# A change to a kernel

A Trainium2 kernel in raw Bass. Each change is traced through the code before it is run; then its result is given, and at the end why.

## The inputs

From the reference program:

~~~python
D_MODEL = 1024
BATCH = 1
SEQ = 512
DEPTH = 1
N_HEADS = 8
HEAD_DIM = 64
N_KV_GROUPS = 2
HEADS_PER_GROUP = N_HEADS // N_KV_GROUPS
ATTN_WIDTH = N_HEADS * HEAD_DIM
KV_WIDTH = N_KV_GROUPS * HEAD_DIM
CMP_BLOCK = 32
CMP_STRIDE = 16
CMP_HIDDEN = 128
SEL_BLOCK = 64
SEL_TOP = 16
WINDOW = 512
Q_CHUNK = 64
FORCE_BONUS = 1.0e4
NEG_INF = -1.0e30
CONV_CH = 512
CONV_WIDTH = 31
FFN_DIM = 2816
FFN_CONV_WIDTH = 3
NORM_EPS = 1e-6
IN_SIZES = (ATTN_WIDTH, KV_WIDTH, KV_WIDTH, KV_WIDTH, KV_WIDTH, KV_WIDTH, KV_WIDTH,
            3 * N_HEADS, 2 * CONV_CH, 2 * D_MODEL)
N_IN = sum(IN_SIZES)
DEPTH_2 = 2
GRID_W = 64
Q_BLOCK = 128
EPS = 1e-6
ROPE_THETA = 10000.0
A_HEADS = 8
A_KV_HEADS = 2
A_GROUPS = A_HEADS // A_KV_HEADS
A_Q = A_HEADS * HEAD_DIM
A_KV = A_KV_HEADS * HEAD_DIM
A_OUT = A_Q
B_HEADS = 8
B_NOPE = 64
B_ROPE = 32
B_V = 64
B_Q_LORA = 256
B_KV_LORA = 128
B_OUT = B_HEADS * B_V
C_HEADS = 16
C_KV_HEADS = 4
C_GROUPS = C_HEADS // C_KV_HEADS
WINDOW_2 = 128
def setup_inputs(seed=0):
    out = dict(first_inputs(seed))
    for name, value in second_inputs(seed + 1).items():
        if name != "x":
            out[name + "_2"] = value
    return out
def setup_inputs(seed=0):
    import zlib
    import numpy as np
    out = dict(_drawn_inputs(seed))
    spreads = {}
    factors = {'cmp_pe_k': 8.0,
     'cmp_pe_v': 2.926,
     'conv_dw_b': 3.756,
     'conv_ln_g': 2.813,
     'conv_ln_b': 7.92,
     'ffn_dw_b': 4.115,
     'norm_w_2': 8.0,
     'ada_b_2': 4.52,
     'a_q_norm_2': 8.0,
     'a_k_norm_2': 8.0,
     'b_q_lora_norm_2': 8.0,
     'b_kv_lora_norm_2': 8.0,
     'b_w_uq_2': 3.18,
     'b_w_uk_2': 3.374,
     'c_sink_2': 8.0,
     'final_norm_2': 2.842}
    for name, (base, spread) in spreads.items():
        noise = np.random.default_rng([zlib.crc32(name.encode()), seed]).standard_normal(out[name].shape)
        drawn = base * np.exp(spread * noise) if base else spread * noise
        out[name] = __import__('jax').numpy.asarray(drawn.astype(out[name].dtype))
    for name, factor in factors.items():
        out[name] = (out[name] * factor).astype(out[name].dtype)
    return out
~~~

## The kernel

This version passes the check below. Parts that the changes do not touch are left out, as marked.

~~~python
from contextlib import ExitStack
import numpy as np
import concourse.bass as bass
from concourse import mybir
F32 = mybir.dt.float32
F32R = mybir.dt.float32r
I32 = mybir.dt.int32
ACT = mybir.ActivationFunctionType
ALU = mybir.AluOpType
AX_X = mybir.AxisListType.X
P = 128
T = 512
TT = T // P
D = 1024
DC = D // P
# ... lines 16 to 25 left out
FFN = 2816
FC = FFN // P
# ... lines 28 to 31 left out
UNITS = (
# ... lines 33 to 50 left out
UNIT = {u: n for n, u in enumerate(UNITS)}
NU = len(UNITS)
WS = 5
# ... lines 54 to 68 left out
AB_FILL = [("ega", 3), ("egb", 0), ("egb", 1), ("egb", 2), ("egb", 3)]
# ... lines 70 to 75 left out
    a = p // 4 * 8 + p % 4
    return a, a + 4
def c_slope(h):
# ... lines 79 to 84 stand in the diff
def fa_first(i):
    return (i - 20) // 2 if 20 <= i < 36 and i % 2 == 0 else None
def ada_late(i):
# ... lines 88 to 92 left out
    def up(self, key, by=1):
        self.n += by
        self.found[(self.name, key)] = self.n
        return self.sem, by
    def at(self, key):
        return self.sem, self.known.get((self.name, key), 1)
class Banks:
    def __init__(self, tiles, signals, known, found):
        self.tiles, self.signals, self.known, self.found = tiles, signals, known, found
        self.last, self.turn = {}, {}
    def take(self, pe, pool, key):
        n = self.turn.get(pool, 0)
        self.turn[pool] = n + 1
        b = pool[n % len(pool)]
        if b in self.last:
            name, step = self.known.get(("freed", self.last[b]), ("sq_ready", "x"))
            pe.wait_ge(*self.signals[name].at(step))
        self.last[b] = key
        self.found[("bank", key)] = b
        return self.tiles[b]
    def of(self, key):
        return self.tiles[self.known.get(("bank", key), 0)]
    def freed(self, key, signal, step):
        self.found[("freed", key)] = (signal.name, step)
LIN, SC, TR, OB = (0, 1), (2, 3), (4, 5), (6, 7)
WIDE = LIN + SC
H_BANKS = (6, 7)
UP, CACT = (0, 1, 2, 3, 6, 7), (4, 5)
N_FILL, N_S, N_O = (0,), (1, 2), (3, 6)
EOUT_BANKS = (0, 1, 2)
AB_FILL_BANK, AB_S, AB_O = (0,), (1, 2), (3, 6)
C_FILL, C_S, C_T, C_O, C_R = (0, 3), (1, 2), (4, 5), (6,), (7,)
def program(nc, d, out, known):
    found = {}
    ctx = ExitStack()
    with ctx:
        def sb(name, cols, dt=F32):
            return ctx.enter_context(nc.sbuf_tensor(name, [P] + list(cols), dt))
# ... lines 131 to 134 left out
        bank = Banks([ctx.enter_context(nc.psum_tensor(f"bank{b}", [P, 512], F32)) for b in range(8)],
                     signals, known, found)
# ... lines 137 to 140 left out
        with nc.sbuf_tensor("first", [P, 16 * T], F32) as first_use:
            pass
        ysplit = sb("ysplit", [16, T], F32R)
        z = first_use[:, 8 * T:8 * T + CC * ZW].rearrange("p (c t) -> p c t", c=CC)
        ctap = first_use[:, 8 * T + CC * ZW:8 * T + CC * ZW + CC * TAPS].rearrange("p (c n) -> p c n", c=CC)
        def yhi(k):
            return ysplit[:, k // 4 * 8 + k % 4, :]
        def ylo(k):
            return ysplit[:, k // 4 * 8 + 4 + k % 4, :]
        whi = sb("whi", [WS, D], F32R)
        with nc.sbuf_tensor("raw", [P, WS, D], F32) as raw:
            pass
        wlo = sb("wlo", [WS, D], F32R)
        ident, ones = sb("ident", [P]), sb("ones", [2])
        cols = sb("cols", [NCOLS])
        stat = sb("stat", [24, 16])
        nmax, rsum, rinv = sb("nmax", [192]), sb("rsum", [192]), sb("rinv", [192])
        XB, AB = DC * T, 18048
        xbuf = sb("xbuf", [XB])
        with nc.sbuf_tensor("arena", [P, AB], F32) as arena:
# ... lines 161 to 167 stand in the diff
        xT = xbuf[:].rearrange("p (c t) -> p c t", c=DC)
        place = [0]
        def area(n, at=None):
            if at is not None:
                place[0] = at
            a = place[0]
            place[0] += n
            assert place[0] <= AB, place[0]
            return arena[:, a:a + n]
        def col(name, i=0, n=1):
            return cols[:, COLS[name][0] + i:COLS[name][0] + i + n]
# ... lines 179 to 188 left out
        tail = place[0]
# ... lines 190 to 195 left out
        hs = sb("hs", [2, T])
# ... lines 197 to 219 left out
        modc, modp = sb("modc", [2, 3 * DC]), sb("modp", [2, 3 * DC])
        sq_sum = {"n2": arena[:, tail + T:tail + 2 * T], "f": ua[:, 0, :], "e": ua[:, 1, :]}
        statf = stat[:].rearrange("p a b -> p (a b)")
        EY, EV = 256, 296
        def st40(at):
            return statf[:, at:at + 40]
        ecq = chunks(arena[:, 10 * T:12 * T], 2)
        area(NR, 0)
# ... lines 228 to 233 stand in the diff
        abt = area(4 * T).rearrange("p (s h n) -> p s h n", s=2, h=2)
        zero = area(T)
        eq = chunks(arena[:, ab_at:ab_at + 4 * T], 4)
# ... lines 237 to 239 left out
        late = first_use[:, 8 * T:16 * T]
        cosA, sinA = late[:, 0:T], late[:, T:2 * T]
        uq = late[:, 2 * T:2 * T + 1536].rearrange("p (k h m) -> p k h m", k=2, h=8)
        uk, uv = late[:, 2 * T + 1536:3 * T + 1536], late[:, 3 * T + 1536:4 * T + 1536]
        cosT = late[:, 7 * T:8 * T]
        vB = chunks(h_use[:, 0:4 * T], 4)
# ... lines 246 to 251 stand in the diff
        otmp = chunks(area(2 * T), 2)
        osgr = area(T)
        p3 = area(3 * 2 * 3 * P).rearrange("p (s h n) -> p s h n", s=3, h=2)
# ... lines 255 to 263 left out
        gn, fgn = sb("gn", [2, DC]), sb("fgn", [DC])
# ... lines 265 to 268 left out
        unit_done = signal("unit_done")
        pe_did = signal("pe_did")
# ... lines 271 to 274 left out
        act_did = signal("act_did")
# ... lines 276 to 278 left out
        dve_did = signal("dve_did")
# ... lines 280 to 289 left out
        tabload = signal("tabload")
# ... lines 291 to 310 left out
        def _(pe):
            mm = nc.tensor.matmul
            def h_parts(k):
# ... lines 314 to 320 stand in the diff
                def piece(k):
                    if k == 0:
                        pe.wait_ge(w_split.sem, u + 1)
                        state["b"] = bank.take(pe, pool, (name, i))
                    if first:
                        pe.wait_ge(*first(k))
                    b = state["b"]
                    hi, lo = src(k)
                    for part, (w, x) in enumerate(((whi, hi), (whi, lo), (wlo, hi))):
# ... lines 330 to 340 stand in the diff
                for tt in range(TT):
                    m = nc.tensor.transpose(b[:, tt * P:(tt + 1) * P], src[:, tt * P:(tt + 1) * P], ident[:, :])
                m.then_inc(*pe_did.up((name, i, "T")))
            def sums(name, c, n, src=None, ready=None, pool=TR):
                pe.wait_ge(*(ready(c) if ready else sq_ready.at((name, c))))
                if c == 0:
                    bank.take(pe, pool, (name, "sum"))
                b = bank.tiles[found[("bank", (name, "sum"))]]
                x = src[:, c, :] if src is not None else sqt[:, known.get(("sqslot", (name, c)), 0), :]
                for tt in range(TT):
                    m = mm(b[:, tt:tt + 1], x[:, tt * P:(tt + 1) * P], ones[:, 0:1],
                           start=(c == 0 and tt == 0), stop=(c == n - 1), skip_group_check=True)
                m.then_inc(*pe_did.up((name, "sum", c)))
# ... lines 354 to 366 left out
            def sums_once(name, pool=TR):
                b = bank.take(pe, pool, (name, "sum"))
                sums_of(name, b).then_inc(*pe_did.up((name, "sum")))
            def spread(name, c0, pool=TR, at=0):
                pe.wait_ge(*dve_did.at((name, "stat")))
                b = bank.take(pe, pool, (name, "spread"))
                for tt in range(TT):
                    m = mm(b[:, tt * P:(tt + 1) * P], stat[:, c0, at + tt:at + tt + 1].to_broadcast([P, P]),
                           ident[:, :], start=True, stop=True)
                m.then_inc(*pe_did.up((name, "spread")))
            def norm(name, c0=0):
                stats(name, DC)
                spread(name, c0)
# ... lines 380 to 402 left out
            def n_values(s):
# ... lines 404 to 407 left out
                b = bank.tiles[found[("bank", ("O", "N", s // TT))]]
                for kt in range(qt + 1):
                    for half in range(2):
                        m = mm(b[64 * half:64 * half + 64, qt * P:(qt + 1) * P],
                               vtok[:, kt, br * P + half * HD:br * P + half * HD + HD],
                               npt[:, s % 2, half, kt * P:(kt + 1) * P], start=(kt == 0), stop=(kt == qt),
                               skip_group_check=True)
# ... lines 415 to 483 left out
            for i in range(n + 4):
# ... lines 485 to 492 left out
                if i % TT == 0:
                    part = unit(*(("ga", i // TT) if i < n else ("gb", 0)), inline=False, pool=N_FILL)
# ... lines 495 to 516 left out
            for i in range(DC):
# ... lines 518 to 529 left out
                m.then_inc(*unit_done.up(u))
            for i in range(DC):
                unit("wout", i, first=(lambda k: dve_did.at(("m", k))) if i == 0 else None)
            for i in range(2 * FC):
                part = unit("up", i, src=y_parts, first=(lambda k: dve_did.at(("n2lo", k))) if i == 0 else None,
                            inline=False, pool=UP)
# ... lines 536 to 541 left out
            def down_block(i, n):
                b = bank.tiles[n]
                u = UNIT[("down", i)]
                hi, lo = h_parts(i % DC)
# ... lines 546 to 551 left out
            for i in range(FC):
# ... lines 553 to 555 left out
                for n in (2, 3, 6, 7, 4, 5, 1, 0) if i < LATE else ():
                    if i == 0:
                        bank.take(pe, (n,), ("down", n))
                    m = down_block(i, n)
# ... lines 560 to 566 stand in the diff
            for n in range(DC):
                for i in range(LATE, FC):
                    m = down_block(i, n)
                    if n == DC - 1:
# ... lines 571 to 579 stand in the diff
                    bank.take(pe, TR, ("qk", "sum"))
                b = bank.tiles[found[("bank", ("qk", "sum"))]]
                for tt in range(TT):
                    m = mm(b[:, tt * 10 + 2 * c:tt * 10 + 2 * c + 2],
# ... lines 584 to 598 stand in the diff
            head_sums(4)
            spread("ckv", 11)
            unit("ega", 0)
            pe.wait_ge(*dve_did.at(("qk", "stat")))
            b = bank.take(pe, TR, ("qk", "spread"))
# ... lines 604 to 608 left out
            m.then_inc(*pe_did.up(("qk", "spread")))
# ... lines 610 to 636 left out
            def ab_values(s):
# ... lines 638 to 641 left out
                b = bank.tiles[found[("bank", ("O", "AB", p))]]
                for kt in range(TT):
                    for half in range(2):
                        v = ev[:, kt, half * HD:half * HD + HD] if p < 4 \
                            else vB[:, kt, (2 * p - 8 + half) * HD:(2 * p - 7 + half) * HD]
                        m = mm(b[64 * half:64 * half + 64, qt * P:(qt + 1) * P], v,
                               abt[:, s % 2, half, kt * P:(kt + 1) * P], start=(kt == 0), stop=(kt == TT - 1),
                               skip_group_check=True)
# ... lines 650 to 659 left out
            def values_b(tt):
                if tt == 0:
                    pe.wait_ge(*dve_did.at("ckv"))
# ... lines 663 to 680 left out
            for i in range(n + 4):
# ... lines 682 to 695 left out
                if i < 2 * len(AB_FILL):
                    if i % 2 == 0:
                        part = unit(*AB_FILL[i // 2], inline=False, pool=AB_FILL_BANK)
                    for k in range(4):
                        part(i % 2 * 4 + k)
                for j, k0, k1 in EOUT_FIRST.get(i, ()):
                    if k0 == 0:
                        eout[j] = unit("eout", j, src=e_parts, first=lambda k: dve_did.at(("ey", k)), inline=False,
                                       pool=EOUT_BANKS)
                    for k in range(k0, k1):
                        eout[j](k)
            for j in range(len(eout)):
# ... lines 708 to 717 stand in the diff
                unit("ov", i)
            turn_unit("ov", 0, otmp[:, 0, :])
            unit("og", 0)
# ... lines 721 to 740 left out
            def c_values(i):
# ... lines 742 to 749 left out
                for kt in (qt - 1,) if qt < TT - 1 else (qt - 1, qt):
                    q0 = max(kt - 1, 0)
                    nq = min(kt + 1, TT - 1) - q0 + 1
                    for half in range(2):
                        g = p // 4 * 2 + half
                        m = mm(b[64 * half:64 * half + 64, q0 * P:(q0 + nq) * P], ov[:, kt, g * HD:(g + 1) * HD],
                               pt_c(p, half, kt, q0 - kt + 1, nq), start=(kt == 0), stop=(kt == TT - 1),
                               skip_group_check=True)
# ... lines 758 to 771 left out
            for i in range(n + 4):
                if i < n:
                    c_scores(i)
                if i < n - TT:
                    part = unit("og", i // TT + 1, inline=False, pool=C_FILL) if i % TT == 0 else part
# ... lines 777 to 816 left out
        def _(sp):
            for c in range(DC):
                sp.dma_start(xT[:, c, :], d["xT"][c]).then_inc(*xload[c].up(0, 16))
            sp.dma_start(cols[:, :], d["cols"]).then_inc(*loaded.up("cols", 16))
            def load(turn, s, wait):
                if wait:
                    sp.wait_ge(unit_done.sem, turn * WS + (s + 1 - WS))
                u = turn * WS + s
                src = d["w"][bass.ds(u, 1)] if wait else d["w"][u:u + 1]
                sp.dma_start(raw[:, s, :], src.rearrange("a p n -> (a p) n")).then_inc(landed[s].sem, 16)
# ... lines 827 to 833 left out
            for i in range(DC):
                sp.wait_ge(*dve_did.at(("res", i)))
                sp.dma_start(out[i], xT[:, i, :]).then_inc(*stored.up(i, 16))
            sp.wait_ge(*stored.at(DC - 1))
        @block.scalar
        def _(act):
            A = nc.scalar.activation
            sqn = [0]
            def square(name, c, src, ready, scale=1.0):
                s = sqn[0] % 2
                if sqn[0] >= 2:
                    act.wait_ge(*sqkeys[sqn[0] - 2])
                found[("sqslot", (name, c))] = s
                if name in sq_sum and c == DC - 1:
                    sqkeys.append(pe_did.at(("fe" if name in "fe" else name, "sum")))
                elif name in sq_sum:
                    sqkeys.append(dve_did.at((name, "acc", c)))
                else:
                    sqkeys.append(pe_did.at((name, "sum", c)))
                sqn[0] += 1
                if ready is not None:
                    act.wait_ge(*ready)
                A(sqt[:, s, :], src, ACT.Square, scale=scale).then_inc(*sq_ready.up((name, c)))
            sqkeys = []
            def root(name, n=TT):
# ... lines 859 to 866 stand in the diff
                    else:
                        A(hhi[:, c, :], h_bank(c), ACT.Identity, bias=shift(c))\
                            .then_inc(*act_did.up((name, "hhi", c)))
            for c in range(DC):
                square("n1", c, xT[:, c, :], xload[c].at(0))
# ... lines 872 to 879 left out
            act.wait_ge(*dve_did.at(("n1", "hs", DC - 1)))
            act.dma_start(w1v, d["w1"][1].rearrange("p (j m) -> p j m", m=P)).then_inc(*w1v_load.up(("w1", 1), 16))
            for c in range(CC):
                act.wait_ge(*unit_done.at(UNIT[("conv", 2 * c + 1)]))
# ... lines 884 to 888 left out
            def q_evac(i):
                act.wait_ge(*unit_done.at(UNIT[("q", i)]))
                A(qkr[:, i, :], bank.of(("q", i))[:, :], ACT.Copy, scale=col("qsn", i))\
                    .then_inc(*act_did.up(("q", i)))
            for i in K_ORDER:
                act.wait_ge(*unit_done.at(UNIT[("k", i)]))
# ... lines 895 to 898 left out
            for i in range(4):
                if i == 2:
                    act.wait_ge(*dve_did.at("cubic"))
                    A(gel[:, 0, 256:256 + 4 * NCP], gel[:, 0, 128:128 + 4 * NCP], ACT.Tanh,
                      scale=0.7978845608028654).then_inc(*act_did.up("gelu"))
                if i == 3:
                    q_evac(0)
                if i < 3:
                    act.wait_ge(*unit_done.at(UNIT[("tok", i)]))
                    A(tokbuf(i), bank.of(("tok", i))[:, :], ACT.Copy).then_inc(*act_did.up(("tok", i, "copy")))
# ... lines 909 to 1008 left out
            for i in range(DC):
                act.wait_ge(*dve_did.at(("m", i)))
                act.dma_start(xT[:, i, :], d["xT"][i]).then_inc(*xload[i].up(1, 16))
            act.dma_start(cact, d["c"]).then_inc(*c_load.up("c", 16))
            for i in range(DC):
                square("n2", i, xT[:, i, :], dve_did.at(("x1", i)))
                A(yhi(i), xT[:, i, :], ACT.Copy, scale=col("n2g", i)).then_inc(*act_did.up(("n2hi", i)))
            act.wait_ge(*c_load.at("c"))
            A(ada[:, 0, :], cact, ACT.Tanh, scale=0.5).then_inc(*act_did.up("cact"))
            act.wait_ge(*pe_did.at(("n2", "spread")))
            A(spread2, bank.of(("n2", "spread"))[:, :], ACT.Copy).then_inc(*act_did.up("spread2"))
            bank.freed(("n2", "spread"), act_did, "spread2")
            def ffn_conv(i):
# ... lines 1022 to 1024 left out
                A(ua[:, i % 4, :], bank.of(("up", i))[:, :], ACT.Identity,
                  scale=col("ffw", order_up(i) * 3 + 2), bias=col("ffb", order_up(i)))\
# ... lines 1027 to 1031 left out
            def fa_high(i):
                if i >= DC:
                    act.wait_ge(*unit_done.at(UNIT[("down", i - DC)]))
                act.wait_ge(*dve_did.at(("fs", i)))
                A(hhi[:, i % DC, :], fa[:, i, :], ACT.Copy, scale=0.5).then_inc(*act_did.up(("fhi", i)))
# ... lines 1037 to 1052 left out
            ffn_tanh(FC - 1)
            ada_load(ADA_UP + 1)
            for i in range(DC, FC):
                fa_high(i)
                for j in ada_late(i):
# ... lines 1058 to 1071 stand in the diff
            def square_unit(name, i, key, c):
                act.wait_ge(*unit_done.at(UNIT[(name, i)]))
                square(key, c, bank.of((name, i))[:, :], None)
            def tok_evac(name, i, dst):
                act.wait_ge(*pe_did.at((name, i, "T")))
                A(dst, bank.of((name, i, "T"))[:, :].rearrange("p (t n) -> p t n", t=TT), ACT.Copy)\
                    .then_inc(*act_did.up((name, i)))
                bank.freed((name, i, "T"), act_did, (name, i))
            def squared(name, i, key, c, dst, scale):
                act.wait_ge(*unit_done.at(UNIT[(name, i)]))
# ... lines 1082 to 1089 stand in the diff
            for i in range(4):
                squared("eq", i, "qk", i, eq[:, i, :], col("qn"))
            squared("ek", 0, "qk", 4, ek[:, :], col("kn"))
            evac("ev", 0, evtmp, key=("ev", 0, "copy"))
            bank.freed(("ev", 0), act_did, ("ev", 0, "copy"))
            def gate_tanh(name, i):
                act.wait_ge(*unit_done.at(UNIT[(name, i)]))
                A(esg[:, i + (4 if name == "egb" else 0), :], bank.of((name, i))[:, :], ACT.Tanh, scale=0.5)\
                    .then_inc(*act_did.up((name, i)))
            def q_high(c):
                act.wait_ge(*dve_did.at(("eq", c)))
                A(qkr[:, c, :], eq[:, c, :], ACT.Copy).then_inc(*act_did.up(("eqhi", c)))
# ... lines 1102 to 1108 left out
            A(qkr[:, 8, :], ek, ACT.Copy).then_inc(*act_did.up("ekhi"))
            gate_tanh("ega", 1)
            gate_tanh("ega", 2)
            def ab_exp(s):
                p, qt = ab_steps[s]
                for half in range(2):
                    x = n_col(p, half, qt)
                    act.wait_ge(*sm_ready.at(("AB", s)))
                    A(abp[:, s % 3, half, :], abp[:, s % 3, half, :], ACT.Exp, bias=nmax[:, x:x + 1],
                      scale=ab_scale(p, half, qt), accum_out=rsum[:, x:x + 1]).then_inc(*p_ready.up(("AB", s, half)))
# ... lines 1119 to 1126 left out
            def prep_copy(name, i, dst, rows):
                act.wait_ge(*pe_did.at((name, i)))
                A(dst, bank.of((name, i))[0:rows, :], ACT.Copy).then_inc(*act_did.up((name, i)))
                bank.freed((name, i), act_did, (name, i))
            n = len(ab_steps)
            for i in range(n + 7):
# ... lines 1133 to 1147 left out
                if i >= 8 and (i - 8) % TT == 0:
                    p = (i - 8) // TT
                    act.wait_ge(*dve_did.at(("AB", "y", p)))
# ... lines 1151 to 1162 stand in the diff
                evac("ov", i, otmp[:, i, :], key=("ov", i, "copy"))
                bank.freed(("ov", i), act_did, ("ov", i, "copy"))
            for i in range(2):
                tok_evac("ov", i, ov[:, :, i * P:(i + 1) * P])
            def og_evac(i):
                act.wait_ge(*unit_done.at(UNIT[("og", i)]))
                if i >= 3:
                    act.wait_ge(*dve_did.at(("C", "sgr", i - 3)))
                A(osg[:, i % 3, :], bank.of(("og", i))[:, :], ACT.Tanh, scale=0.5).then_inc(*act_did.up(("og", i)))
            def c_exp(i):
                p, qt = c_steps[i]
                w = c_window(qt)[1] * P
                for half in range(2):
                    x = c_col(p, half, qt)
                    act.wait_ge(*sm_ready.at(("C", i, half)))
                    A(p3[:, i % 3, half, 0:w], p3[:, i % 3, half, 0:w], ACT.Exp, bias=nmax[:, x:x + 1],
                      scale=-1.0, accum_out=rsum[:, x:x + 1]).then_inc(*p_ready.up(("C", i, half)))
# ... lines 1180 to 1190 left out
            for i in range(n + 5):
# ... lines 1192 to 1202 left out
                if i >= 8 and (i - 8) % TT == 0:
                    p = (i - 8) // TT
                    act.wait_ge(*dve_did.at(("C", "y", p)))
                    A(yhi(p), otmp[:, p % 2, :], ACT.Copy, scale=0.5).then_inc(*act_did.up(("C", "yhi", p)))
# ... lines 1207 to 1210 left out
        def _(dve):
            V = nc.vector
            def link(ins):
                ins.then_inc(*dve_did.up(("link", dve_did.n)))
                dve.wait_ge(dve_did.sem, dve_did.n)
# ... lines 1216 to 1219 left out
            def inverse_root(y, b, n, key=None):
                v, t = b[:, 128:128 + n], b[:, 192:192 + n]
                if key in ROOTS:
                    V.reciprocal(t, v).then_inc(*dve_did.up((key, "square")))
# ... lines 1224 to 1230 left out
            def rstd(name, c0, scale):
                b = bank.of((name, "sum"))
                link(V.tensor_scalar(b[:, 128:128 + TT], b[:, 0:TT], scale, EPS, ALU.mult, ALU.add))
                inverse_root(stat[:, c0, 0:TT], b, TT, name)
                bank.freed((name, "sum"), dve_did, ("link", dve_did.n - 1))
                found[("dve_did", (name, "stat"))] = dve_did.n
            def add_square(name, c):
                x = sqt[:, known.get(("sqslot", (name, c)), 0), :]
                dve.wait_ge(*sq_ready.at((name, c)))
                if c:
                    dve.wait_ge(*dve_did.at((name, "acc", c - 1)))
# ... lines 1242 to 1251 stand in the diff
                        V.scalar_tensor_tensor(h_bank(c), src(c), gain(c), b[:, :], ALU.mult, ALU.mult)\
                            .then_inc(*dve_did.up((name, "hs", c)))
                        if c == DC - 1:
                            bank.freed((name, "spread"), dve_did, (name, "hs", c))
                    if c >= 1:
                        k = c - 1
                        dve.wait_ge(*act_did.at((name, "hhi", k)))
                        if shift is None:
                            V.tensor_tensor(hlo[:, k, :], h_bank(k), hhi[:, k, :].bitcast(F32),
                                            ALU.subtract).then_inc(*dve_did.up((name, "h", k)))
                        else:
# ... lines 1263 to 1268 stand in the diff
                h_split(name, src, gain, shift)
            link(V.memset(z[:, :, 0:TAPS - 1], 0.0))
            dve.wait_ge(*loaded.at("cols"))
            link(V.tensor_scalar(ctap, col("dww", 0, CC * TAPS).rearrange("p (c n) -> p c n", c=CC), 0.5, None,
                                 ALU.mult))
            norm("n1", lambda c: col("n1g", c))
# ... lines 1275 to 1393 left out
                    V.tensor_tensor_reduce(np_[:, s % 3, half, 0:L], bank.of(("S", "N", s, half))[:, 0:L],
                                           dist[:, T - L:T], -n_slope(i + 4 * half), 3.0e38, ALU.add, ALU.min,
                                           nmax[:, x:x + 1]).then_inc(*sm_ready.up(("N", s, half)))
# ... lines 1397 to 1404 left out
            def n_out(p):
# ... lines 1406 to 1408 left out
                dst = nacc(i) if b == 0 else hs[:, 0, :]
# ... lines 1410 to 1551 left out
            def fa_low(i):
                dve.wait_ge(*act_did.at(("fhi", i)))
                V.scalar_tensor_tensor(hlo[:, i % DC, :], fa[:, i, :], 0.5, hhi[:, i % DC, :].bitcast(F32),
                                       ALU.mult, ALU.subtract).then_inc(*dve_did.up(("fa", i)))
            def ffn_scale(i):
                dve.wait_ge(*unit_done.at(UNIT[("up", i)]))
# ... lines 1558 to 1590 left out
            def modulation():
                dve.wait_ge(*dve_did.at(("ada", 6 * DC - 1)))
                mod = modc[:].rearrange("p l c -> p (l c)")
                link(V.tensor_tensor(mod, mod, col("adab", 0, 6 * DC), ALU.add))
                link(V.tensor_tensor(mod, mod, modp[:].rearrange("p l c -> p (l c)"), ALU.add))
                for layer in range(2):
# ... lines 1597 to 1602 stand in the diff
                fa_low(i)
                for j in ada_late(i):
                    ada_unit(j)
            for i in range(DC):
                if i < DC - 1:
                    dve.wait_ge(*pe_did.at(("down", i)))
                else:
                    dve.wait_ge(*unit_done.at(UNIT[("down", FC - 1)]))
                V.tensor_tensor(xT[:, i, :], xT[:, i, :], bank.of(("down", i))[:, :], ALU.add)\
# ... lines 1612 to 1619 stand in the diff
                dve.wait_ge(*pe_did.at((name, "spread")))
                for c in range(DC):
                    V.scalar_tensor_tensor(xT[:, c, :], xT[:, c, :], gain(c), bank.of((name, "spread"))[:, :],
                                           ALU.mult, ALU.mult).then_inc(*dve_did.up((key, c)))
                bank.freed((name, "spread"), dve_did, (key, DC - 1))
            dve.wait_ge(*pe_did.at(("fe", "sum")))
            b = bank.of(("fe", "sum"))
            v, w = b[:, 128:128 + 2 * TT], stat[:, 2, 0:TT]
            link(V.tensor_scalar(v[:, 0:TT], b[:, 0:TT], 1.0 / D, EPS, ALU.mult, ALU.add))
            link(V.tensor_scalar(w, v[:, 0:TT], EPS * D, None, ALU.mult))
            link(V.tensor_tensor(w, b[:, TT:2 * TT], w, ALU.add))
            link(V.tensor_scalar(v[:, TT:2 * TT], w, 1.0 / D, None, ALU.mult))
            inverse_root(stat[:, 0, 0:2 * TT], b, 2 * TT, "fe")
# ... lines 1633 to 1639 stand in the diff
                                       ALU.mult, ALU.mult).then_inc(*dve_did.up(("xn", c)))
            bank.freed(("f", "spread"), dve_did, ("xn", DC - 1))
            def rope(x, t, cos, sin, last):
# ... lines 1643 to 1647 left out
            dve.wait_ge(*pe_did.at(("cq", "sum", 1)))
            rstd("cq", 8, 1.0 / 256)
            link(V.tensor_scalar(stat[:, 9, 0:TT], stat[:, 8, 0:TT], 96.0 ** -0.5, None, ALU.mult))
            dve.wait_ge(*pe_did.at(("ckv", "sum", 0)))
            rstd("ckv", 11, 1.0 / P)
            dve.wait_ge(*tabload.at("all"))
# ... lines 1654 to 1656 left out
            dve.wait_ge(*pe_did.at(("qk", "sum", 4)))
# ... lines 1658 to 1662 left out
            dve.wait_ge(*pe_did.at(("ckv", "spread")))
            V.tensor_tensor(eckv[:, :], eckv[:, :], bank.of(("ckv", "spread"))[:, :], ALU.mult)\
                .then_inc(*dve_did.up("ckv"))
            bank.freed(("ckv", "spread"), dve_did, "ckv")
            dve.wait_ge(*act_did.at(("ek", 0)))
            dve.wait_ge(*pe_did.at(("qk", "spread")))
# ... lines 1669 to 1682 left out
            V.tensor_tensor(qkr[:, 9, :], ek, qkr[:, 8, :].bitcast(F32), ALU.subtract).then_inc(*dve_did.up("eklo"))
# ... lines 1684 to 1694 left out
                    link(V.tensor_tensor_reduce(abp[:, s % 3, half, :], bank.of(("S", "AB", s, half))[:, :], zero, 1.0,
                                                -3.0e38, ALU.add, ALU.max, nmax[:, x + half:x + half + 1]))
# ... lines 1697 to 1716 left out
                V.tensor_tensor(sgr, bank.of(("AB", "R", p))[:, :], esg[:, p, :], ALU.mult)\
# ... lines 1718 to 1727 left out
            for i in range(n + 7):
# ... lines 1729 to 1744 left out
                if i >= 9 and (i - 9) % TT == 0:
                    p = (i - 9) // TT
                    hi, lo = (yhi(p), ylo(p)) if p < 4 else (qkr[:, p - 4, :], qkr[:, p, :])
                    dve.wait_ge(*act_did.at(("AB", "yhi", p)))
                    V.scalar_tensor_tensor(lo, sqt[:, p % 2, :], 0.5, hi.bitcast(F32), ALU.mult, ALU.subtract)\
                        .then_inc(*dve_did.up(("ey", p)))
            def residual(name, i, layer, key):
                dve.wait_ge(*unit_done.at(UNIT[(name, i)]))
                V.scalar_tensor_tensor(xT[:, i, :], bank.of((name, i))[:, :], modc[:, layer, 2 * DC + i:2 * DC + i + 1],
                                       xT[:, i, :], ALU.mult, ALU.add).then_inc(*dve_did.up((key, i)))
                bank.freed((name, i), dve_did, (key, i))
# ... lines 1756 to 1763 stand in the diff
                V.scalar_tensor_tensor(lo, bank.of((name, i))[:, :], scale, hi.bitcast(F32), ALU.mult, ALU.subtract)\
                    .then_inc(*dve_did.up((name + "lo", i)))
                bank.freed((name, i), dve_did, (name + "lo", i))
            for i in range(DC):
                low("oq", i, yhi(i), ylo(i), col("qsc", i))
# ... lines 1769 to 1779 left out
                    V.tensor_tensor_reduce(p3[:, i % 3, half, 0:nk * P], bank.of(("S", i, half))[:, 0:nk * P],
                                           distC[:, j0:j0 + nk * P], -c_slope(h), nsink[:, h:h + 1],
                                           ALU.add, ALU.min, nmax[:, x:x + 1])\
# ... lines 1783 to 1790 left out
                V.tensor_copy(pt_cols(p, 1, qt), bank.of(("T", i, 1))[:, 0:nk * P].rearrange("p (k n) -> p k n", k=nk))\
# ... lines 1792 to 1845 left out
def kernel(**inputs):
# ... lines 1847 to 1851 left out
        return np.concatenate(blocks, axis=1)
    w_in = a["w_in"][0]
    at = np.cumsum([0, 512, 128, 128, 128, 128, 128, 128, 24, 1024, 2048])
    col = lambda w, start, n=P: w[:, start:start + n]
    pair = lambda w, start, h0, h1: cat(col(w, start + h0 * HD, HD), col(w, start + h1 * HD, HD))
    up, down = a["ffn_w_up"][0], a["ffn_w_down"][0]
# ... lines 1858 to 1941 left out
    cosA, sinA = np.cos(angA), np.sin(angA) * sign
    cosT, sinT = np.cos(angT), np.sin(angT) * sign
# ... lines 1944 to 1961 left out
~~~

## The check

Each version is built for the chip and then run in the instruction-level simulator with its race detector on. The run must end, and the outputs must be finite and agree with the reference within bounds. A version can fail by a data race, a semaphore race, a deadlock, NaN or inf, wrong values, a read of memory that it has not written, or a refusal by the build. The simulator fills memory that was never written with NaN and refuses most reads of bytes that still belong to an earlier tile.

## Change 1, to the kernel above

~~~diff
--- before.py
+++ after.py
@@ -79,6 +79,8 @@
     return 2.0 ** (-8.0 * (h + 1) / C_HEADS)
 def order_up(i):
     return i // 2 + (i % 2) * FC
+RAW_BANKS, BIAS_BANK = (0, 1, 2), (3,)
+RAW_E, RAW_O = (("ecq", 0), ("ecq", 1), ("eckv", 0)), (("oq", 0), ("oq", 1), ("oq", 2))
 ROOTS = ("n1", "fe", "o", "z")
 ADA_AT = 4
 ADA_UP = 2 * FC - ADA_AT
@@ -161,7 +163,7 @@
             pass
         NR = 12 * T + 4 * NCP
         split_r = sb("split_r", [NR], F32R)
-        sb("arena_rest", [AB - NR])
+        arena_r = sb("arena_rest", [AB - NR], F32R)
         okr = split_r[:, 0:4 * T].rearrange("p (c t) -> p c t", c=4)
         qkr = split_r[:, 0:12 * T].rearrange("p (c t) -> p c t", c=12)
         kcmp = split_r[:, 12 * T:NR].rearrange("p (c n) -> p c n", c=2)
@@ -228,6 +230,7 @@
         ev = area(TT * P).rearrange("p (t n) -> p t n", t=TT)
         eckv, ekr = area(T), area(T)
         sinT = area(T)
+        esg_at = place[0]
         esg = chunks(area(8 * T), 8)
         ab_at = place[0]
         abp = area(6 * T).rearrange("p (s h n) -> p s h n", s=3, h=2)
@@ -246,6 +249,13 @@
         QF = [h_use[:, 4 * T:5 * T], h_use[:, 5 * T:6 * T], arena[:, 8 * T:9 * T], arena[:, 9 * T:10 * T]]
         KF = [h_use[:, 6 * T:7 * T], h_use[:, 7 * T:8 * T], cosA, sinA]
         sgr, ropet = hs[:, 0, :], hs[:, 1, :]
+        rsb = hs[:, 0, :]
+        shr = sb("shr", [2, DC, 2], F32R)
+        rawb = statf[:, 340:346]
+        def raw_e(k):
+            return yhi(k), ylo(k)
+        def raw_o(k):
+            return ysplit[:, 8 + k, :], arena_r[:, esg_at - NR + k * T:esg_at - NR + (k + 1) * T]
         area(4 * T, 0)
         ov = area(TT * 256).rearrange("p (t n) -> p t n", t=TT)
         osg = chunks(area(3 * T), 3)
@@ -314,7 +324,7 @@
                 return hhi[:, k, :], hlo[:, k, :]
             def y_parts(k):
                 return yhi(k), ylo(k)
-            def unit(name, i, src=h_parts, first=None, inline=True, pool=WIDE):
+            def unit(name, i, src=h_parts, first=None, inline=True, pool=WIDE, tail=None):
                 u = UNIT[(name, i)]
                 s = u % WS
                 state = {}
@@ -330,11 +340,31 @@
                         m = mm(b[:, :], w[:, s, k * P:(k + 1) * P], x,
                                start=(k == 0 and part == 0), stop=(k == DC - 1 and part == 2))
                     if k == DC - 1:
+                        if tail:
+                            m = tail(s)
                         m.then_inc(*unit_done.up(u))
                 if inline:
                     for k in range(DC):
                         piece(k)
                 return piece
+            def bias(tag, layer, j, s):
+                b = bank.take(pe, BIAS_BANK, (tag, "bias", j))
+                for k in range(DC):
+                    for w in (whi, wlo):
+                        m = mm(b[:, 0:2], w[:, s, k * P:(k + 1) * P], shr[:, layer, k, :],
+                               start=(k == 0 and w is whi), stop=(k == DC - 1 and w is wlo), skip_group_check=True)
+                return m
+            def raw_units(tag, layer, units, src, sums_, spread_):
+                def after_first(s):
+                    sums_()
+                    return bias(tag, layer, 0, s)
+                unit(*units[0], src=src, first=lambda k: dve_did.at((tag, "rlo", k)), pool=RAW_BANKS, tail=after_first)
+                part = unit(*units[1], src=src, inline=False, pool=RAW_BANKS, tail=lambda s: bias(tag, layer, 1, s))
+                for k in range(DC):
+                    part(k)
+                    if k == 3:
+                        spread_()
+                unit(*units[2], src=src, pool=RAW_BANKS, tail=lambda s: bias(tag, layer, 2, s))
             def turn_unit(name, i, src):
                 pe.wait_ge(*act_did.at((name, i, "copy")))
                 b = bank.take(pe, TR, (name, i, "T"))
@@ -560,7 +590,7 @@
                 if i < LATE:
                     m.then_inc(*unit_done.up(u))
             def double_sums():
-                b = bank.take(pe, (0,), ("fe", "sum"))
+                b = bank.take(pe, TR, ("fe", "sum"))
                 for half, name in enumerate(("f", "e")):
                     m = sums_of(name, b, half * TT)
                 m.then_inc(*pe_did.up(("fe", "sum")))
@@ -571,9 +601,6 @@
                         m.then_inc(*unit_done.up(UNIT[("down", i)]))
                     elif i == FC - 1:
                         m.then_inc(*pe_did.up(("down", n)))
-            double_sums()
-            spread("e", 0, at=TT)
-            spread("f", 0)
             def head_sums(c):
                 pe.wait_ge(*sq_ready.at(("qk", c)))
                 if c == 0:
@@ -584,15 +611,15 @@
                            sqt[:, known.get(("sqslot", ("qk", c)), 0), tt * P:(tt + 1) * P], sel2[:, :],
                            start=(c == 0 and tt == 0), stop=(c == 4), skip_group_check=True)
                 m.then_inc(*pe_did.up(("qk", "sum", c)))
-            unit("ecq", 0, first=lambda k: dve_did.at(("e", "h", k)))
-            unit("ecq", 1)
+            raw_units("e", 0, RAW_E, raw_e, double_sums, lambda: spread("e", 0, at=TT))
+            spread("f", 0)
+            unit("ekr", 0, first=lambda k: dve_did.at(("e", "h", k)), pool=BIAS_BANK)
             sums("cq", 0, 2)
-            unit("eckv", 0)
             sums("cq", 1, 2)
-            unit("ekr", 0)
-            sums("ckv", 0, 1)
             for c in range(5):
                 unit(*(("eq", c) if c < 4 else ("ek", 0)))
+                if c == 0:
+                    sums("ckv", 0, 1)
                 if c:
                     head_sums(c - 1)
             unit("ev", 0)
@@ -708,10 +735,9 @@
                 eout[j](DC - 1)
             for i in range(len(eout), DC):
                 unit("eout", i, src=e_parts)
-            sums_once("o")
-            spread("o", 0)
-            for i in range(DC):
-                unit("oq", i, first=(lambda k: dve_did.at(("o", "h", k))) if i == 0 else None)
+            raw_units("o", 1, RAW_O, raw_o, lambda: sums_once("o"), lambda: spread("o", 0))
+            for i in range(len(RAW_O), DC):
+                unit("oq", i, first=(lambda k: dve_did.at(("o", "h", k))) if i == len(RAW_O) else None)
             for i in range(2):
                 unit("ok", i)
             for i in range(2):
@@ -859,8 +885,19 @@
                 b = bank.of((name, "sum"))
                 act.wait_ge(*dve_did.at((name, "square")))
                 A(stat[:, 0, 0:n], b[:, 192:192 + n], ACT.Sqrt).then_inc(*act_did.up((name, "root")))
-            def h_high(name, n=DC, shift=None):
-                for c in range(n):
+            def raw_high(tag, c, src, gain, ready):
+                act.wait_ge(*ready)
+                A(src(c)[0], xT[:, c, :], ACT.Copy, scale=gain).then_inc(*act_did.up((tag, "rhi", c)))
+            def rms_copy(tag):
+                act.wait_ge(*pe_did.at((tag, "spread")))
+                A(rsb, bank.of((tag, "spread"))[:, :], ACT.Copy).then_inc(*act_did.up((tag, "rsb")))
+            def raw_add(unit_, x):
+                act.wait_ge(*dve_did.at((*unit_, "scaled")))
+                b = bank.of(unit_)[:, :]
+                A(b, b, ACT.Identity, bias=rawb[:, x:x + 1]).then_inc(*act_did.up((*unit_, "added")))
+                act.wait_ge(*act_did.at((*unit_, "added")))
+            def h_high(name, first=0, n=DC, shift=None):
+                for c in range(first, n):
                     act.wait_ge(*dve_did.at((name, "hs", c)))
                     if shift is None:
                         A(hhi[:, c, :], h_bank(c), ACT.Copy).then_inc(*act_did.up((name, "hhi", c)))
@@ -1058,14 +1095,11 @@
                     if j + 2 < 6 * DC:
                         ada_load(j + 2)
             for i in range(DC):
-                square("f", i, xT[:, i, :], dve_did.at(("x2", i)))
+                raw_high("e", i, raw_e, fgn[:, i:i + 1], dve_did.at(("x2", i)))
+                square("f", i, xT[:, i, :], None)
                 square("e", i, xT[:, i, :], None, scale=col("fg", i))
-            act.wait_ge(*unit_done.at(UNIT[("down", FC - 1)]))
-            for dst, name in ((cosA, "cosA"), (sinA, "sinA"), (cosT, "cosT"), (sinT, "sinT"), (uk, "uk"), (uv, "uv")):
-                act.dma_start(dst, d[name]).then_inc(*tabload.up(name, 16))
-            act.dma_start(late[:, 2 * T:2 * T + 1536], d["uq"]).then_inc(*tabload.up("all", 16))
             root("fe", 2 * TT)
-            h_high("e", shift=lambda c: modc[:, 0, c:c + 1])
+            rms_copy("e")
             def evac(name, i, dst, func=ACT.Copy, scale=1.0, key=None):
                 act.wait_ge(*unit_done.at(UNIT[(name, i)]))
                 A(dst, bank.of((name, i))[:, :], func, scale=scale).then_inc(*act_did.up(key or (name, i)))
@@ -1082,8 +1116,17 @@
                 square(key, c, bank.of((name, i))[:, :], None)
                 evac(name, i, dst, ACT.Copy, scale)
                 bank.freed((name, i), act_did, (name, i))
-            for i in range(2):
-                squared("ecq", i, "cq", i, ecq[:, i, :], col("cqg", i))
+            e_shift = lambda c: modc[:, 0, c:c + 1]
+            raw_add(RAW_E[0], 0)
+            squared("ecq", 0, "cq", 0, ecq[:, 0, :], col("cqg", 0))
+            h_high("e", 0, 3, e_shift)
+            raw_add(RAW_E[1], 1)
+            squared("ecq", 1, "cq", 1, ecq[:, 1, :], col("cqg", 1))
+            h_high("e", 3, DC, e_shift)
+            raw_add(RAW_E[2], 2)
+            for dst, name in ((cosA, "cosA"), (sinA, "sinA"), (cosT, "cosT"), (sinT, "sinT"), (uk, "uk"), (uv, "uv")):
+                act.dma_start(dst, d[name]).then_inc(*tabload.up(name, 16))
+            act.dma_start(late[:, 2 * T:2 * T + 1536], d["uq"]).then_inc(*tabload.up("all", 16))
             squared("eckv", 0, "ckv", 0, eckv[:, :], col("ckvg"))
             evac("ekr", 0, ekr[:, :])
             bank.freed(("ekr", 0), act_did, ("ekr", 0))
@@ -1151,12 +1194,18 @@
                     A(yhi(p) if p < 4 else qkr[:, p - 4, :], sqt[:, p % 2, :], ACT.Copy, scale=0.5)\
                         .then_inc(*act_did.up(("AB", "yhi", p)))
             for i in range(DC):
-                square("o", i, xT[:, i, :], dve_did.at(("x3", i)))
+                raw_high("o", i, raw_o, gn[:, 1, i:i + 1], dve_did.at(("x3", i)))
+                square("o", i, xT[:, i, :], None)
             root("o")
-            h_high("o", shift=lambda c: modc[:, 1, c:c + 1])
+            rms_copy("o")
+            o_shift = lambda c: modc[:, 1, c:c + 1]
             act.dma_start(distC, d["distC"]).then_inc(*tabload.up("distC", 16))
             for i in range(DC):
+                if i < len(RAW_O):
+                    raw_add(RAW_O[i], 3 + i)
                 evac("oq", i, yhi(i), scale=col("qsc", i))
+                if i < 2:
+                    h_high("o", 3 * i, (3, DC)[i], o_shift)
             for i in range(2):
                 evac("ok", i, okr[:, i, :])
             for i in range(2):
@@ -1242,10 +1291,22 @@
                     V.tensor_tensor(sq_sum[name], sq_sum[name], x, ALU.add).then_inc(*dve_did.up((name, "acc", c)))
                 else:
                     V.tensor_copy(sq_sum[name], x).then_inc(*dve_did.up((name, "acc", c)))
-            def h_split(name, src, gain, shift=None):
+            def raw_low(tag, c, src, gain):
+                hi, lo = src(c)
+                dve.wait_ge(*act_did.at((tag, "rhi", c)))
+                V.scalar_tensor_tensor(lo, xT[:, c, :], gain, hi.bitcast(F32), ALU.mult, ALU.subtract)\
+                    .then_inc(*dve_did.up((tag, "rlo", c)))
+            def raw_scale(tag, unit_, j, x):
+                dve.wait_ge(*unit_done.at(UNIT[unit_]))
+                link(V.tensor_reduce(rawb[:, x:x + 1], bank.of((tag, "bias", j))[:, 0:2], AX_X, ALU.add))
+                bank.freed((tag, "bias", j), dve_did, ("link", dve_did.n - 1))
+                dve.wait_ge(*act_did.at((tag, "rsb")))
+                b = bank.of(unit_)[:, :]
+                V.tensor_tensor(b, b, rsb, ALU.mult).then_inc(*dve_did.up((*unit_, "scaled")))
+            def h_split(name, src, gain, shift=None, first=0, n=DC + 1):
                 dve.wait_ge(*pe_did.at((name, "spread")))
                 b = bank.of((name, "spread"))
-                for c in range(DC + 1):
+                for c in range(first, n):
                     if c < DC:
                         if c >= 2:
                             dve.wait_ge(*dve_did.at((name, "h", c - 2)))
@@ -1263,6 +1324,13 @@
                             V.scalar_tensor_tensor(hlo[:, k, :], h_bank(k), shift(k),
                                                    hhi[:, k, :].bitcast(F32), ALU.add, ALU.subtract)\
                                 .then_inc(*dve_did.up((name, "h", k)))
+            def raw_split(tag, units, x, gain, shift):
+                src = lambda c: xT[:, c, :]
+                raw_scale(tag, units[0], 0, x)
+                h_split(tag, src, gain, shift, 0, 3)
+                raw_scale(tag, units[1], 1, x + 1)
+                h_split(tag, src, gain, shift, 3)
+                raw_scale(tag, units[2], 2, x + 2)
             def norm(name, gain, src=lambda c: xT[:, c, :], scale=1.0 / D, shift=None):
                 dve.wait_ge(*pe_did.at((name, "sum", DC - 1) if name == "n1" else (name, "sum")))
                 rstd(name, 0, scale)
@@ -1597,6 +1665,8 @@
                     link(V.scalar_tensor_tensor(gn[:, layer, :], modc[:, layer, DC:2 * DC], 1.0,
                                                 col("nw", layer * DC, DC), ALU.add, ALU.mult))
                 link(V.tensor_tensor(fgn[:, :], gn[:, 0, :], col("fg", 0, DC), ALU.mult))
+                link(V.tensor_copy(shr[:, :, :, 0], modc[:, :, 0:DC]))
+                link(V.tensor_tensor(shr[:, :, :, 1], modc[:, :, 0:DC], shr[:, :, :, 0].bitcast(F32), ALU.subtract))
             for i in range(DC, FC):
                 if i == DC + 9:
                     modulation()
@@ -1612,8 +1682,10 @@
                     .then_inc(*dve_did.up(("x2", i)))
                 bank.freed(("down", i), dve_did, ("x2", i))
                 if i:
+                    raw_low("e", i - 1, raw_e, fgn[:, i - 1:i])
                     add_square("f", i - 1)
                     add_square("e", i - 1)
+            raw_low("e", DC - 1, raw_e, fgn[:, DC - 1:DC])
             def norm_in_place(name, gain, key):
                 dve.wait_ge(*pe_did.at((name, "sum")))
                 rstd(name, 0, 1.0 / D)
@@ -1633,7 +1705,7 @@
             bank.freed(("fe", "sum"), dve_did, ("link", dve_did.n - 1))
             for name in ("e", "f"):
                 found[("dve_did", (name, "stat"))] = dve_did.n
-            h_split("e", lambda c: xT[:, c, :], lambda c: fgn[:, c:c + 1], shift=lambda c: modc[:, 0, c:c + 1])
+            raw_split("e", RAW_E, 0, lambda c: fgn[:, c:c + 1], lambda c: modc[:, 0, c:c + 1])
             dve.wait_ge(*pe_did.at(("f", "spread")))
             for c in range(DC):
                 V.scalar_tensor_tensor(xT[:, c, :], xT[:, c, :], col("fg", c), bank.of(("f", "spread"))[:, :],
@@ -1756,8 +1828,12 @@
             for i in range(DC):
                 residual("eout", i, 0, "x3")
                 if i:
+                    raw_low("o", i - 1, raw_o, gn[:, 1, i - 1:i])
                     add_square("o", i - 1)
-            norm("o", lambda c: gn[:, 1, c:c + 1], shift=lambda c: modc[:, 1, c:c + 1])
+            raw_low("o", DC - 1, raw_o, gn[:, 1, DC - 1:DC])
+            dve.wait_ge(*pe_did.at(("o", "sum")))
+            rstd("o", 0, 1.0 / D)
+            raw_split("o", RAW_O, 3, lambda c: gn[:, 1, c:c + 1], lambda c: modc[:, 1, c:c + 1])
             link(V.tensor_scalar(nsink[:, :], col("sink", 0, C_HEADS), -1.0, None, ALU.mult))
             def low(name, i, hi, lo, scale):
                 dve.wait_ge(*act_did.at((name, i)))
~~~

### Trace

1. The hunks in order:
- Constants `RAW_BANKS` (0,1,2), `BIAS_BANK` (3,), `RAW_E`, `RAW_O`.
- `arena_rest` becomes F32R `arena_r`; `esg_at` is recorded.
- `rsb = hs[:, 0, :]`, `shr` (32 columns), `rawb` (stat columns 340 to 345), `raw_e` and `raw_o`.
- PE: `unit` gains `tail`; `bias` and `raw_units` are new.
- `("fe","sum")` moves from bank 0 to TR.
- PE order for "e" changes: three raw units, spread f, ekr in bank 3, sums moved.
- "o" gets raw units oq 0 to 2.
- ACT: `raw_high`, `rms_copy`, `raw_add`, split `h_high`; table loads move after `raw_add(RAW_E[2], 2)`.
- DVE: `raw_low`, `raw_scale`, ranged `h_split`, `raw_split`, `shr` writes.

2. Space and operands. `shr` adds 2*8*2*4 = 128 bytes per partition, and `arena_r` keeps its size. The `rawb` columns lie above `EV` 296 plus 40 = 336 and below 384. Row 21 of `stat` has no other printed user. `V.tensor_tensor(b, b, rsb, ALU.mult)` has one PSUM input, within the Trainium skill's PSUM limit of one for VectorE. The bias matmul has F32R on both sides, and `shr` is written by DVE as F32R. Operands are legal.

3. Is the algebra right? The old h is x * spread * gain + shift. The new unit computes W(x * gain), multiplies by `rsb` (the spread, per token along the free axis) and adds W·shift per output partition. The shift is split into hi and lo in two columns, both weight halves multiply both columns, and `tensor_reduce` over 0:2 adds them. `fgn` = gn * fg, as `h_split` used. The products agree.

4. Accumulation flags. `start=(k == 0 and w is whi)` holds once per bias group, in bank 3. Unit 0's group in bank 0 has stopped before `tail(s)`. The spread at k = 3 of unit 1 writes bank 4 or 5, while unit 1's open group is in bank 1. No zero region is shared, because a start clears only its own bank.

5. Weight slots. Does the next load overwrite slot s while bias reads it? `m = tail(s)` precedes `m.then_inc(*unit_done.up(u))`, so the increment sits on the last bias matmul, and matmuls complete in order on PE. Unit order stays ecq0, ecq1, eckv, ekr, so `unit_done` counts stay aligned.

6. "e", raw inputs. ACT trip i = 0: wait x2 0, write yhi(0), square f, square e. DVE trip 1: x2 1, `raw_low` 0 waits rhi 0, then the acc adds. ACT trip 1 needs x2 1 before rhi 1, then f's slot from acc f 0. DVE reaches that after rhi 0, which is already given. Trip 4 has the same shape. Last trip: `raw_low` 7 waits only rhi 7, which ACT gives before square f 7. No cycle. The earlier ysplit readers, the "up" units, precede the down matmuls behind every x2.

7. "e", the handshakes. PE: ecq0 in bank 0, fe sum, bias 0 in bank 3 (waits x2 3), unit_done; ecq1 pieces 0 to 3; spread e waits the stat. DVE: fe sum, roots with ACT's `root`, then `raw_scale` 0 waits unit_done ecq0 and rsb. ACT `rms_copy` needs spread e, which needs that stat and nothing later. Bias 1 waits the freed link of bias 0, issued before DVE's rsb wait. DVE then runs c = 0, 1, 2, needing hhi 0 and 1; ACT gives these after `raw_add` 0 and the evac. `raw_scale` 1 needs ecq1, and ACT waits its "scaled". At c = 3 DVE needs `h` 1 and hhi 2: the first range produced `h` 0 and 1, and `h_high(0, 3)` produced hhi 2. At c = 8 it finishes k = 7. `raw_scale` 2 frees bank 3 for ekr. The chain runs out.

8. Does ACT's read of the spread bank collide with DVE's? `h_split` reads it only after `dve.wait_ge(*act_did.at((tag, "rsb")))` in `raw_scale` 0, so the two are ordered. ACT's in-place add on bank 0 follows "scaled", and the evac follows the wait on "added". The bias reduce in bank 3 is fenced from the next bias by its freed link.

9. TR turns: fe sum, e spread, f spread, cq sum, ckv sum, qk sum. f spread takes fe sum's bank after its link; cq sum takes e spread's after hs 7; ckv sum takes f spread's after xn 7; qk sum takes cq sum's after `rstd("cq")`. ACT's square ckv waits cq sum 0, which PE issues after ekr, and ekr needs only `h` 7 and the bias link. ACT's square of qk 1 needs ckv sum 0, which PE issues right after eq 0. No cycle.

10. Removed block: the wait on down FC-1 ahead of the table DMAs. `late` is `first_use[:, 8T:16T]`, the bytes of ysplit rows 8 to 15, which `raw_e` now uses for k ≥ 4. Would cosA overwrite them under eckv? The DMAs now follow `raw_add(RAW_E[2], 2)`, whose "scaled" follows unit_done of eckv, the last raw reader. This closes it, and the down wait is implied too. DVE's `tabload.at("all")` comes after `raw_split`, so it cannot block the issue.

11. "o" bytes. hi goes to ysplit 8 to 15, lo to the 8T of esg. `eout` reads yhi and ylo for p < 4, rows 0 to 7, plus qkr, so rows 8 to 15 hold only spent tables. x3 0 follows eout 0, which follows ey 7, so AB's reads of cosA, KF, uk and esg are done. Evac of oq 0 writes row 0; oq 4 writes row 8 only after unit oq 4, hence after oq 2. `low` for oq 4 writes row 12, also after.

12. "o" banks. RAW_BANKS equals EOUT_BANKS as a tuple, so the turn counter is shared; `bank.of` tracks the actual bank. oq 3 may wait on `low("oq", 0)`, which follows `raw_split`; that needs only oq 0 to 2 and ACT's two `h_high` ranges. No hang.

13. `rsb` shares bytes with `sgr`. For "e" its last reader is DVE's `raw_scale` 2, and sgr's write is later on DVE, behind the `link` waits of `rstd("cq", ...)`. For "o" ACT writes it after spread o, behind all of AB.

14. distC is now loaded after `rms_copy("o")` rather than after all of `h_high("o")`, while oq 1 and 2 still read esg's bytes. Its address is in lines left out, so this stays undecided; no printed line shows an overlap. p3 is first written in the C part and otmp by the ov evacs, both after oq 2.

15. Weighing: no printed line yields a fault. The riskiest new access is the table DMA over ysplit rows 8 to 15, closed by `raw_add(RAW_E[2], 2)` standing before it. The unseen place of distC is the main residue, and it would show as a data race. The expectation is a pass.

Verdict before the run: it passes the check (chance of passing: 71 in 100).

### Result

The version passed the check. It also gave the right result on a Trainium2 chip.

## Why change 1 passed

A near version failed with a data race:

~~~text
PsumBankConflict: PSUM bank conflict (core 0): PE WRITE(bank3) and the earlier DVE READ(bank3) both use PSUM bank 3, partitions 0-31, and nothing orders them: the earlier instruction is DVE instruction #910 and engine PE is only synchronized with DVE instructions through #909.
Prior Instruction I-11240 : DVE TensorReduce wait:S[unit_done]>=118 out=[dt.float32@stat_set+340:[[384, 128], [1, 1]]] in=[dt.float32@bank3_set:[[512, 128], [1, 2]]] op=AluOpType.add axis=AxisListType.X  update:S[dve_did]++1
[cut]
~~~

From that version to this one:

~~~diff
--- before.py
+++ after.py
@@ -349,10 +349,8 @@
                 return piece
             def bias(tag, layer, j, s):
-                if j == 0:
-                    bank.take(pe, BIAS_BANK, (tag, "bias"))
-                b = bank.tiles[BIAS_BANK[0]]
+                b = bank.take(pe, BIAS_BANK, (tag, "bias", j))
                 for k in range(DC):
                     for w in (whi, wlo):
-                        m = mm(b[:, 2 * j:2 * j + 2], w[:, s, k * P:(k + 1) * P], shr[:, layer, k, :],
+                        m = mm(b[:, 0:2], w[:, s, k * P:(k + 1) * P], shr[:, layer, k, :],
                                start=(k == 0 and w is whi), stop=(k == DC - 1 and w is wlo), skip_group_check=True)
                 return m
@@ -616,5 +614,5 @@
             raw_units("e", 0, RAW_E, raw_e, double_sums, lambda: spread("e", 0, at=TT))
             spread("f", 0)
-            unit("ekr", 0, first=lambda k: dve_did.at(("e", "h", k)))
+            unit("ekr", 0, first=lambda k: dve_did.at(("e", "h", k)), pool=BIAS_BANK)
             sums("cq", 0, 2)
             sums("cq", 1, 2)
@@ -1301,7 +1299,6 @@
             def raw_scale(tag, unit_, j, x):
                 dve.wait_ge(*unit_done.at(UNIT[unit_]))
-                link(V.tensor_reduce(rawb[:, x:x + 1], bank.of((tag, "bias"))[:, 2 * j:2 * j + 2], AX_X, ALU.add))
-                if j == 2:
-                    bank.freed((tag, "bias"), dve_did, ("link", dve_did.n - 1))
+                link(V.tensor_reduce(rawb[:, x:x + 1], bank.of((tag, "bias", j))[:, 0:2], AX_X, ALU.add))
+                bank.freed((tag, "bias", j), dve_did, ("link", dve_did.n - 1))
                 dve.wait_ge(*act_did.at((tag, "rsb")))
                 b = bank.of(unit_)[:, :]
~~~

The easiest place to break is bank 3, which takes three small bias groups in a row for each of "e" and "o". PE writes a group in the tail of each raw unit, while DVE reads the previous group with `tensor_reduce`.

The near version took the bank only for j == 0 and put the groups in columns `2 * j:2 * j + 2`. The columns were disjoint, but nothing made PE wait for DVE's reduce before the next bias write. The message names this pair: PE WRITE(bank3) against DVE TensorReduce #910, with PE synchronized only through #909. The Trainium skill's PSUM page gives the rule: a TensorE write and a VectorE read in one bank and quadrant collide whatever the columns.

Here `b = bank.take(pe, BIAS_BANK, (tag, "bias", j))` runs for every j, and `bank.freed((tag, "bias", j), dve_did, ("link", dve_did.n - 1))` records each reduce's own increment. `take` therefore waits for the previous group's reduce before the second and the third group of each three. `pool=BIAS_BANK` for ekr also makes `unit("ekr", 0, ...)` wait for the third "e" reduce. `raw_scale` issues the reduce before its rsb wait, PE issues the spread behind rsb ahead of bias 1, and no reduce waits on PE work that follows the group it holds back, so the added PE waits close no cycle.

The trace in hindsight. The forecast was right. Step 7 decided the case: "Bias 1 waits the freed link of bias 0, issued before DVE's rsb wait" states both the ordering that the near version lacked and why it does not hang. Step 8 repeats the fence for the reduce.

Step 2 is right in "Row 21 of `stat` has no other printed user". Rows are 16 wide, so row 21 is columns 336 to 351, which hold `rawb`; the search covers only printed lines, so it does not rule out a user in the lines left out. Step 12's "the turn counter is shared" is sound, since both tuples are (0, 1, 2).

Step 14 rested on the unprinted place of distC; the pass settles that doubt for the checker, and the chip's right result agrees.

To carry over. When small matmul groups of successive units share one PSUM bank that VectorE reads between them, check that each new group waits for the previous read; disjoint columns do not order them.
